# A change to a kernel

A Trainium2 kernel in Tile. Each change is traced through the code before it is run; then its result is given, and at the end why.

## The reference

~~~python
import jax, jax.numpy as jnp
from jax import lax
import numpy as np
D_MODEL = 1024
BATCH = 1
SEQ = 2048
DEPTH = 1
CHUNK = 64
POOL_WIDTH = D_MODEL // 2
POOL_GROUPS = 4
POOL_GROUP_DIM = POOL_WIDTH // POOL_GROUPS
POOL_WINDOWS = (2, 4, 8, 16)
CONV_WIDTH = D_MODEL // 2
CONV_K = 31
D_FF = 4 * D_MODEL
IN_COLS = POOL_WIDTH + 2 * CONV_WIDTH + 2 * D_MODEL
EPS = 1e-6
kernel_name = "hybrid_pool_conformer_conv_gated_block"
def rmsnorm(x, g):
    xf = x.astype(jnp.float32)
    y = xf * lax.rsqrt(jnp.mean(xf * xf, axis=-1, keepdims=True) + EPS)
    return (y * g.astype(jnp.float32)).astype(x.dtype)
def layernorm(x, g, b):
    xf = x.astype(jnp.float32)
    mu = jnp.mean(xf, axis=-1, keepdims=True)
    var = jnp.mean(jnp.square(xf - mu), axis=-1, keepdims=True)
    y = (xf - mu) * lax.rsqrt(var + EPS)
    return (y * g.astype(jnp.float32) + b.astype(jnp.float32)).astype(x.dtype)
def trailing_mean_minus_self(u, window):
    uf = u.astype(jnp.float32)
    c = jnp.cumsum(uf, axis=1)
    c_prev = jnp.pad(c, ((0, 0), (window, 0), (0, 0)))[:, : u.shape[1], :]
    count = jnp.minimum(jnp.arange(1, u.shape[1] + 1, dtype=jnp.float32), float(window))
    mean = (c - c_prev) / count[None, :, None]
    return (mean - uf).astype(u.dtype)
def pool_mixer(u, pool_w, pool_scale, w_pool_out):
    groups = jnp.split(u, POOL_GROUPS, axis=-1)
    pooled = jnp.stack([trailing_mean_minus_self(g, w) for g, w in zip(groups, POOL_WINDOWS)], axis=2)
    mixed = jnp.einsum('bsgc,gcd->bsgd', pooled, pool_w)
    mixed = mixed.reshape(u.shape) * pool_scale
    return mixed @ w_pool_out
def conformer_conv(glu_in, conv_w, conv_b, ln_g, ln_b, w_conv_out):
    a, gate = jnp.split(glu_in, 2, axis=-1)
    v = a * jax.nn.sigmoid(gate)
    rhs = conv_w.astype(v.dtype)[:, None, :]
    v = lax.conv_general_dilated(v, rhs, window_strides=(1,), padding=[(CONV_K - 1, 0)],
                                 dimension_numbers=('NWC', 'WIO', 'NWC'),
                                 feature_group_count=CONV_WIDTH) + conv_b
    v = layernorm(v, ln_g, ln_b)
    v = jax.nn.silu(v)
    return v @ w_conv_out
def setup_inputs(seed: int = 0) -> dict:
    key = jax.random.key(seed)
    ks = jax.random.split(key, 20)
    L, D = DEPTH, D_MODEL
    nrm = lambda k, shape, fan_in: jax.random.normal(k, shape, jnp.float32) * (fan_in ** -0.5)
    gain = lambda k, shape: 1.0 + 0.05 * jax.random.normal(k, shape, jnp.float32)
    return {
        "x": jax.random.normal(ks[0], (BATCH, SEQ, D), jnp.float32),
        "norm_mix_pre": gain(ks[1], (L, D)),
        "w_in": nrm(ks[2], (L, D, IN_COLS), D),
        "pool_w": nrm(ks[3], (L, POOL_GROUPS, POOL_GROUP_DIM, POOL_GROUP_DIM), POOL_GROUP_DIM),
        "pool_scale": gain(ks[4], (L, POOL_WIDTH)),
        "w_pool_out": nrm(ks[5], (L, POOL_WIDTH, D), POOL_WIDTH),
        "conv_w": nrm(ks[6], (L, CONV_K, CONV_WIDTH), CONV_K),
        "conv_b": 0.02 * jax.random.normal(ks[7], (L, CONV_WIDTH), jnp.float32),
        "conv_ln_g": gain(ks[8], (L, CONV_WIDTH)),
        "conv_ln_b": 0.02 * jax.random.normal(ks[9], (L, CONV_WIDTH), jnp.float32),
        "w_conv_out": nrm(ks[10], (L, CONV_WIDTH, D), CONV_WIDTH),
        "w_o": nrm(ks[11], (L, D, D), D),
        "norm_mix_post": gain(ks[12], (L, D)),
        "norm_mlp_pre": gain(ks[13], (L, D)),
        "w_up": nrm(ks[14], (L, D, D_FF), D),
        "w_down": nrm(ks[15], (L, D_FF, D), D_FF),
        "norm_mlp_post": gain(ks[16], (L, D)),
    }
def reference(x, norm_mix_pre, w_in, pool_w, pool_scale, w_pool_out, conv_w, conv_b,
              conv_ln_g, conv_ln_b, w_conv_out, w_o, norm_mix_post, norm_mlp_pre,
              w_up, w_down, norm_mlp_post):
    for l in range(DEPTH):
        h = rmsnorm(x, norm_mix_pre[l])
        proj = h @ w_in[l]
        u_pool, u_glu, g_a, g_b = jnp.split(
            proj, [POOL_WIDTH, POOL_WIDTH + 2 * CONV_WIDTH, POOL_WIDTH + 2 * CONV_WIDTH + D_MODEL], axis=-1)
        branch_a = pool_mixer(u_pool, pool_w[l], pool_scale[l], w_pool_out[l])
        branch_b = conformer_conv(u_glu, conv_w[l], conv_b[l], conv_ln_g[l], conv_ln_b[l], w_conv_out[l])
        merged = jax.nn.sigmoid(g_a) * branch_a + jax.nn.sigmoid(g_b) * branch_b
        x = x + rmsnorm(merged @ w_o[l], norm_mix_post[l])
        h = rmsnorm(x, norm_mlp_pre[l])
        f = jnp.square(jax.nn.relu(h @ w_up[l])) @ w_down[l]
        x = x + rmsnorm(f, norm_mlp_post[l])
    return x
_drawn_inputs = setup_inputs
def setup_inputs(seed=0):
    import zlib
    import numpy as np
    out = dict(_drawn_inputs(seed))
    spreads = {}
    factors = {'conv_b': 3.583, 'conv_ln_b': 6.818}
    for name, (base, spread) in spreads.items():
        noise = np.random.default_rng([zlib.crc32(name.encode()), seed]).standard_normal(out[name].shape)
        drawn = base * np.exp(spread * noise) if base else spread * noise
        out[name] = __import__('jax').numpy.asarray(drawn.astype(out[name].dtype))
    for name, factor in factors.items():
        out[name] = (out[name] * factor).astype(out[name].dtype)
    return out
~~~

## The kernel

This version passes the check below. Parts that the changes do not touch are left out, as marked.

~~~python
from contextlib import ExitStack, contextmanager, nullcontext
import concourse.bass as bass
import concourse.tile as tile
from concourse import mybir
from concourse._compat import with_exitstack
from concourse.masks import make_identity
F32 = mybir.dt.float32
F32R = mybir.dt.float32r
I32 = mybir.dt.int32
AF = mybir.ActivationFunctionType
ALU = mybir.AluOpType
NOSYNC = mybir.DependencyInfo(mybir.DependencyClass.NoSync, mybir.DependencyReason.SCHED_ONLY)
P = 128
D = 1024
SEQ = 2048
T = 512
TB = 1024
NB = SEQ // TB
DC = D // P
CPS = DC // 2
CW = 512
CC = CW // P
TAPS = 31
DFF = 4096
SLABS = DFF // D
WINDOWS = (2, 4, 8, 16)
HALO = 16
EPS = 1e-6
AHEAD = 260
URGENT = 1500
SQ = 2.0**-24
MAGIC = float(0x5F3759DF)
C_PRE = 0
C_PSC = 8
C_CB = 12
C_LG = 16
C_LB = 20
C_POST = 24
C_MPRE = 32
C_MPOST = 40
C_CNT = 48
C_CW = C_CNT + 4 * HALO
NCONST = C_CW + CC * TAPS
GLU, POOL, GA, GB = (((4, 2), (5, 3)), ((0, 1),), ((6, 8), (7, 9)), ((10, 12), (11, 13)))
# ... lines 45 to 50 stand in the diff
    return ap.bitcast(F32)
@with_exitstack
def block_kernel(
    ctx: ExitStack,
    tc: tile.TileContext,
    xt: bass.AP,
    w_in: bass.AP,
    w_pool: bass.AP,
    w_po: bass.AP,
    w_co: bass.AP,
    w_o: bass.AP,
    w_up: bass.AP,
    w_down: bass.AP,
    params: bass.AP,
    out: bass.AP,
):
    nc = tc.nc
    def pool(name, bufs, stack=ctx, **kw):
        return stack.enter_context(tc.tile_pool(name=name, bufs=bufs, **kw))
    PS = dict(space=bass.MemoryType.PSUM)
    p_const = pool("const", 1)
    p_dram = pool("dram", 1, space=bass.MemoryType.DRAM)
    p_sm = pool("psm", 2)
    p_wr = pool("pwr", 4)
    p_ws = pool("pws", 2)
    p_wh = pool("pwh", 3)
    p_wl = pool("pwl", 3)
    ps_mm = pool("psmm", 3, **PS)
    ps_rb = pool("psrb", 2, **PS)
    seq = [0]
    def nm(s):
        seq[0] += 1
        return f"{s}_{seq[0]}"
    def mk(pl, tag, dt=F32, shape=(P, TB)):
        return pl.tile(list(shape), dt, tag=tag, name=nm(tag))
    def dram(tag, shape=(P, TB), dt=F32):
        return p_dram.tile(list(shape), dt, tag=nm(tag), name=nm(tag))
    def two(ap):
        return ap.rearrange("p (c t) -> p c t", c=2)
    def per_token(ap):
        return ap.unsqueeze(1).to_broadcast([P, 2, T])
    def add(o, a, b):
        return nc.vector.tensor_tensor(o, a, b, op=ALU.add)
# ... lines 94 to 107 left out
    def ordered(i):
        to = marks.get(mybir.EngineType.PE)
        if to is not None:
# ... lines 111 to 126 left out
    def behind():
        traced = nc.cur_bb.bb.instructions
        last, at = traced[-1], dict(marks)
        yield
        start = next(k for k in reversed(range(len(traced))) if traced[k] is last) + 1
        for i in traced[start:]:
            to = at.get(i.engine, at.get(mybir.EngineType.PE))
            if to is not None:
                tc.add_manual_dep(i, to.name, NOSYNC, reason="background")
# ... lines 136 to 145 left out
    def clear_halos():
        zero = mk(p_ws, "ws")[:, : TAPS - 1]
        nc.gpsimd.memset(zero, 0.0)
        for c in range(CC):
            aside(vd[c][:, : TAPS - 1], zero)
            aside(ud[c][:, :HALO], zero[:, :HALO])
# ... lines 152 to 168 left out
    def split_w(src, n=TB, low=None, home=None):
# ... lines 170 to 172 left out
        if low is None:
# ... lines 174 to 178 left out
    def load_w(src, key):
        with tc.high_priority(offset=ahead[0]):
# ... lines 181 to 183 left out
            w = split_w(raw) if known is None else None
            if key is None:
                return w
        if w is None:
            with tc.high_priority(offset=260):
                w = split_w(raw, low=known)
        if known is None:
# ... lines 191 to 194 left out
    def flush():
# ... lines 196 to 198 left out
        later.clear()
# ... lines 200 to 203 left out
    def matmuls(ps, w, at, rhs, start=True, stop=True, main=True):
        order = passes(len(rhs))
        for n, (wp, k, xp) in enumerate(order):
# ... lines 207 to 229 left out
    def spans(ps):
        if isinstance(ps, tuple):
            return [(slice(q * T, (q + 1) * T), p) for q, p in enumerate(ps)]
        return [(slice(0, TB), ps)]
    def weight_parts(src, key, b, keep, raw):
# ... lines 235 to 265 left out
        def part(i):
            with tc.high_priority(offset=ahead[0]):
# ... lines 268 to 272 left out
            with tc.high_priority(offset=40):
                t = source(i)
                w = raw.pop(("w", i), None)
                if w is None and not ((key, i, "low") in kept and b):
                    w = split_w(t)
            if w is None:
                with tc.high_priority(offset=80):
# ... lines 280 to 286 left out
    def token_parts(ops, raw, pl, tag, tmp, order=(1, 2, 5, 6, 3, 7, 4)):
# ... lines 288 to 331 left out
    class Octet:
# ... lines 333 to 345 left out
        def run(self, i, then, bg):
            w, cells = self.w.pop(i, None) or self.weight(i), self.parts.need(i)
            if then is not None:
                self.parts.need(then)
            acc = {1: "x", 2: "z", 6: "x", 5: "y", 7: "x", 3: "y", 4: "x"}[i]
            if i in (1, 2, 5):
                self.ps[acc] = psum(self.lab)
            ps = self.ps[acc]
            product(ps, w, cells, start=i in (1, 2, 5), stop=i in (2, 3, 4))
            flush()
            if i == 1:
                self.s1 = self.held(ps)
                if self.s2 is not None:
                    self.sink(0, 0, self.s2, self.s1)
            elif i == 2 and self.s1 is None:
                self.s2 = self.held(ps)
            elif i == 2:
                self.sink(0, 0, ps, self.s1)
            elif i == 6:
                self.s6 = self.held(ps)
            elif i == 5:
                self.s5 = self.held(ps)
            elif i == 7:
                self.sink(1, 1, ps, self.s5)
            elif i == 3:
                self.sink(0, 1, ps, self.s6)
            else:
                self.sink(1, 0, ps, None)
            bg()
    LOOK, NORM = (4, 4, 4, 2, 2, 2, 2, 2, 2), (0, 1)
    class Plain:
# ... lines 377 to 382 left out
        def part(self, job):
            t, k = job[1:]
            return (8, 3)[k] if t else ("u", k)
        def weight(self, m, t, k):
            q = 2 * m + k
            low = kept.get((self.key, (1, 2, "21", 4)[q], "low")) if t else None
            with tc.high_priority(offset=URGENT if not t else ahead[0]):
                if q not in self.raw:
                    self.get(q)
                w = split_w(self.raw.pop(q), low=low)
            if not t:
                kept[self.key, (1, 2, "21", 4)[q], "low"] = o = dram("kept")
                aside(o, f32(w[1]))
            return w
        def prepare(self, *job):
            self.w[job] = self.weight(*job)
        def run(self, job, then, bg):
            m, t, k = job
            w = self.w.pop(job, None) or self.weight(*job)
            cells = self.parts.need(self.part(job))
            if then is not None:
                self.parts.need(then)
            if k == 0:
                self.ps = psum(self.lab)
            product(self.ps, w, cells, start=k == 0, stop=k == 1)
            flush()
            bg()
            if k and t:
                self.sink(m, t, self.ps, None)
            elif k:
                self.block[m] = tr()
                mark(nc.scalar.copy(self.block[m], self.ps))
        def norm(self, m):
            o = self.block[m]
            mul(two(o), two(o), per_token(r0[0]))
            self.sink(m, 0, o, None)
    def run_first(o, p, bg, dve):
        jobs = [(o, (m, 1, k)) for m in (0, 1) for k in (0, 1)]
        jobs += [(p, i) for i in (5, 6, 3, 7, 4)]
        for n, (u, i) in enumerate(jobs[:-1]):
            v, j = jobs[min(n + LOOK[n], len(jobs) - 1)]
            u.run(i, v.part(j) if v is o else j, bg)
            if n in NORM:
# ... lines 426 to 440 stand in the diff
    def root_acc(st, ss, inv_n, at=0, start=None, stop=True):
        for g in range(G):
            nc.tensor.matmul(
                st[:, at + g : at + g + 1], ss[:, g * P : (g + 1) * P], inv_n,
                start=start is None or (start and g == 0), stop=stop, skip_group_check=True,
            )
    def root_psum():
        return mk(ps_rb, "rb", F32, (P, T))
    def idle(n, tile, to=None):
        for k in range(n):
            i = nc.tensor.matmul(
                tile.rearrange("p (g q) -> p g q", g=G),
                ones, ones.unsqueeze(1).to_broadcast([P, G, P]), start=True, stop=True,
            ).ins
            if to is not None and k == 0:
                tc.add_manual_dep(i, to.name, NOSYNC, reason="in order")
        return tile
    def root_pe(*ss, inv_n):
        st = root_psum()
        for t, s in enumerate(ss):
            root_acc(st, s, inv_n, t * G)
        return st[:, : len(ss) * G]
    def root_dve(st, q=None):
        n = st.shape[1]
        def sm(tag, dt=F32):
            return small(tag, n, dt)
        a = sm("sa")
        if q is None:
            nc.vector.tensor_scalar(a, st, EPS, None, op0=ALU.add)
        else:
            t = sm("s1")
            mul(t, st, q)
            t2 = sm("s2")
            mul(t2, t, q)
            nc.vector.tensor_scalar(a, t2, SQ**-2, EPS, op0=ALU.mult, op1=ALU.add)
        y = sm("sy", I32)
        nc.vector.tensor_scalar(y, a.bitcast(I32), -0.5, MAGIC, op0=ALU.mult, op1=ALU.add)
        y = f32(y)
        def step(op, x, c, z, tag, o=ALU.mult):
            r = sm(tag)
            nc.vector.scalar_tensor_tensor(r, x, c, z, op0=op, op1=o)
            return r
        h = sm("s1")
# ... lines 484 to 492 left out
        if q is not None:
# ... lines 494 to 518 left out
    def spread_dve(y, tmp):
# ... lines 520 to 523 left out
        if tmp is None:
            return yh, yl
        dg = mk(*tmp, F32R)
        for i, part in enumerate((yh, yl)):
# ... lines 528 to 542 left out
    def spread_pe(dg, w=None, order=False):
# ... lines 544 to 554 left out
        for i in (0, 1):
            nc.tensor.matmul(
                rb, ones if w is None else w, dg[:, i * T : (i + 1) * T],
# ... lines 558 to 560 left out
    def spread_now(st, tmp):
        with tc.high_priority(offset=URGENT):
            return spread_pe(spread_dve(root_dve(st), tmp))
    def spread_steps(y, tmp, lag, got):
        halves = range(y.shape[1] // G)
        dgs = [spread_dve(y[:, t * G : (t + 1) * G], tmp) for t in halves]
        yield lag
        for t in halves:
# ... lines 569 to 573 left out
    class Squares:
        def __init__(self, tmp):
            self.tmp, self.ss = tmp, None
        def add(self, src, scale=1.0, own=False):
            sq = src if own else mk(*self.tmp)
            nc.scalar.activation(sq, src, AF.Square, scale=scale)
            if self.ss is None:
# ... lines 581 to 591 left out
    early = ExitStack()
    p_pw = pool("ppw", 1, early)
    p_y = pool("py", 1, early)
    p_ss = pool("pss", 1, early)
    p_v = pool("pv", 2, early)
# ... lines 597 to 624 left out
    def first_half(o):
        with tc.high_priority(offset=URGENT):
# ... lines 627 to 665 left out
    def first_parts(ops, cells):
        for k in (0, 1):
            ops["u", k] = []
            for j in (0, 1):
                c = 2 * k + j
                hi, lo = mk(*BIG, F32R), mk(*BIG, F32R)
                with tc.high_priority(offset=URGENT):
# ... lines 673 to 707 left out
    def block_out(a, b):
        if b is None:
# ... lines 710 to 713 left out
    def glu(b, parts):
        def one(u):
            sg = {}
            def sink(m, t, ps, s):
                g = block_out(ps, s)
                if m == 0:
                    sg[t] = g if s is not None else tr()
                    mark(nc.scalar.activation(sg[t], g, AF.Sigmoid))
                else:
                    sg[t, 1] = g
                if t in sg and (t, 1) in sg:
                    o = sg[t]
                    mul(o, o, sg[t, 1])
                    for i in (0, 1):
                        at = TAPS - 1 + b * TB + t * T
                        load(vd[2 * u + i][:, at : at + T], o[:, i * T : (i + 1) * T])
            if u == 0 and b == 0:
                return Plain(w_in[0], ("glu", 0), parts, sink, "glu")
            return Octet(w_in, u, b, parts, sink, "glu", "sums")
        return [one(0), one(1)]
    def pool_in(b, parts):
        def sink(m, t, ps, s):
            o = block_out(ps, s)
            if o is ps:
# ... lines 738 to 743 left out
    def gate(b, parts, at, to, lab, keep):
        def one(u):
            def sink(m, t, ps, s):
                g = block_out(ps, s)
                o = tr() if g is ps else g
                mark(nc.scalar.activation(o, g, AF.Sigmoid))
                store(to[b, u + 2 * m, t], o)
            return Octet(w_in, at + u, b, parts, sink, lab, keep)
        return [one(0), one(1)]
    sums, done = {}, set()
    def conv_steps(b, groups, ahead=True):
# ... lines 755 to 759 left out
        for c in groups:
            if v is None:
# ... lines 762 to 786 left out
    def norm_steps(b, lag):
# ... lines 788 to 818 left out
        halves = [ss[:, t * T : (t + 1) * T] for t in (0, 1)]
        def got(t, rb):
            nc.scalar.copy(r[:, t * T : (t + 1) * T], rb)
        yield from inv_rms_steps(halves, inv_c, TR, lag, got)
# ... lines 823 to 843 left out
        raw = mk(p_wr, "wr")[:, :CW]
# ... lines 845 to 896 left out
    def fetch(d, b):
        with tc.high_priority(offset=60):
# ... lines 899 to 906 left out
    def ahead_by_one(keys, fetch_one, n=1):
        coming = []
        for i, k in enumerate(keys):
# ... lines 910 to 912 left out
    def branch_a(b, mixed, bg):
        def gate_of(k):
            sg = tr()
            with tc.high_priority(offset=150) if b else nullcontext():
# ... lines 917 to 919 left out
        for (c, t), sg in ahead_by_one(keys, gate_of, 2):
# ... lines 921 to 927 left out
            with tc.high_priority(offset=URGENT):
                mark(mul(sg, ps, sg))
            load(mad[b, c, t], sg)
            bg()
    def merge(b, bg, made=none):
        z = fetch(zd, b)
        merged = {}
        def gate_of(k):
            sg, ma = tr(), tr()
            with tc.high_priority(offset=100) if b else nullcontext():
# ... lines 938 to 941 left out
        for (c, t), (sg, ma) in ahead_by_one(keys, gate_of, 1 + b):
# ... lines 943 to 957 left out
            bg()
        return merged
    q2, floors = {}, {}
    def out_proj(b, merged, halves, bg, made, early=none):
        o, x, rbs = {}, {}, {}
        chain = None
        def make(c, t):
            mul(two(o[c, t]), two(o[c, t]), per_token(rbs[t]))
            add(x[c, t], x[c, t], o[c, t])
            aside(x1d[b, c, t], x[c, t])
            gained(o[c, t], x[c, t], C_MPRE, c)
            return o[c, t]
        raw = lazily(make)
        for ts in halves:
            sq = {t: Squares(TR) for t in ts}
            for c in range(CPS):
                ws = [load_w(w_o[c % 2, 2 * (c // 2) + i], ("wo", c, i)) for i in (0, 1)]
                for t in ts:
                    ps = psum("wo")
                    for i in (0, 1):
                        for k in (0, 1):
                            i_mm = matmuls(
                                ps[:, i * T : (i + 1) * T], ws[k], 4 * i,
                                cell_rhs([merged[2 * k + j, t] for j in (0, 1)]),
                                start=k == 0, stop=k == 1,
                            )
                    mark(i_mm)
                    flush()
                    o[c, t] = mk(*BIG)
                    sq[t].add(ps)
                    gained(o[c, t], ps, C_POST, c)
                    bg()
                    if (c, t) == (1, 1):
                        early()
                    if chain is not None:
                        with behind():
                            if next(chain, 0) == 0 and c >= 2:
                                made(raw, 2)
            for t in ts:
                for c in range(CPS):
                    x[c, t] = mk(*BIG)
                    aside(x[c, t], xt[b, c, t])
            def roots(ts=ts, sq=sq):
                def got(k, rb):
# ... lines 1002 to 1007 stand in the diff
                    next(g)
                yield 1
                drain(g)
            chain = roots()
        return chain
    WO = tuple((o, i) for i in ((1, 2),) for o in (0, 1) for i in (1, 2))
    WO += tuple((o, i) for i in (6, 7, 4, 5, 3) for o in (0, 1))
    def merged_parts(ops, cells):
        raw = lambda c, t: cells[c, t]
        t1, t2 = {}, {}
        def minus(a, b, home=TR):
            o = mk(*home)
            sub(o, a, b)
            return o
        def part(i, j, x):
            ops.setdefault(i, []).append(split(x, *BIG))
        J = (0, 1)
        for j in J:
            part(1, j, raw(j, 0))
            yield
        for j in J:
            t1[j] = minus(raw(j, 1), raw(j, 0), BIG)
        yield
        for j in J:
            part(2, j, raw(2 + j, 0))
            yield
        for j in J:
            t2[j] = minus(raw(2 + j, 1), t1[j], BIG)
            part(6, j, t2[j])
            yield
        for j in J:
            part(7, j, minus(raw(2 + j, 1), raw(j, 1)))
            yield
        for j in J:
            part(4, j, minus(raw(2 + j, 0), t2[j]))
            yield
        for j in J:
            part(5, j, t1[j])
            yield
        for j in J:
            part(3, j, raw(2 + j, 1))
            yield
    def out_weights(u):
# ... lines 1051 to 1072 left out
        def part(i):
            with tc.high_priority(offset=AHEAD):
# ... lines 1075 to 1077 left out
    def out_proj_2(b, cells, made):
# ... lines 1079 to 1088 left out
        raw = lazily(make)
# ... lines 1090 to 1092 left out
        def sink(c, t, p, s):
            o[c, t] = mk(*BIG)
            if s is not None:
                with tc.high_priority(offset=300):
# ... lines 1097 to 1104 left out
        def roots(t):
            def got(_, rb):
                rbs[t] = rb
            with tc.high_priority(offset=URGENT):
# ... lines 1109 to 1115 left out
        for n, (u, i) in enumerate(WO):
# ... lines 1117 to 1142 left out
            with behind():
# ... lines 1144 to 1148 left out
    def mlp_scale(b, buf):
        st = None
        for t in (0, 1):
# ... lines 1152 to 1162 left out
            if st is None:
# ... lines 1164 to 1178 left out
    def mlp_up(b, parts):
        def one(u):
            f, other = {}, {}
            late = (b and u >= 2) or u >= 4
            def fetch_other():
                h = u - SLABS
                for k, at in (
                    (("T3", (1, h, (0, 0))), ("T2", (1, h, "T1")), ("T4", (0, u, (0, 0))))
                    if u >= SLABS else (("T1", (0, u, (0, 0))),)
                ):
                    other[k] = fo()
                    load(other[k], fd[at])
            def sink(m, t, ps, s):
                o = tr()
                if s is not None:
                    mark(add(o, ps, s))
                    ps = o
                mark(nc.scalar.activation(o, ps, AF.Relu))
                nc.scalar.activation(o, o, AF.Square)
                f[m, t] = o
                def keep(i, cell, how=load):
                    fd[b, u, i] = dram("fd")
                    how(fd[b, u, i], cell)
                if (m, t) != (0, 1) or not late:
                    keep((m, t), o, store)
                if b and (m, t) == (0, 0):
                    for k, d in other.items():
                        if k == "T4":
                            sub(d, d, other["T2"])
                        else:
                            sub(d, o, d)
                        keep(k, d, aside)
                if len(f) == 3 and (1, 0) not in f:
                    d = tr()
                    sub(d, f[1, 1], f[0, 1])
                    keep("t3", d)
                    if late:
                        sub(f[0, 1], f[0, 1], f[0, 0])
                        keep("t1", f[0, 1])
                    if late:
                        e = f["e"] = tr()
                        add(e, d, f[0, 0])
                        keep("t2", e)
                if late and (m, t) == (1, 0):
                    h = tr()
# ... lines 1224 to 1231 stand in the diff
    class Lane:
        def __init__(self, rate, *gens):
            self.rate, self.gens, self.credit, self.wait = rate, list(gens), 0, 0
        def __call__(self):
            if self.wait:
                self.wait -= 1
                return
            self.credit += self.rate
            while self.credit >= 1 and self.gens:
                self.credit -= 1
                n = next(self.gens[0], 0)
                if n == 0:
                    self.gens.pop(0)
                    self.credit += 1
                elif n:
                    self.wait, self.credit = n - 1, 0
        def empty(self):
            with behind():
                for g in self.gens:
                    drain(g)
            self.gens = []
    lanes = []
    def bg():
        with behind():
            for lane in lanes:
                lane()
    def drain(gen):
        for _ in gen:
            pass
    def empty():
        for lane in lanes:
            lane.empty()
        lanes.clear()
    def run(*octets, **left):
        run_octets([o for group in octets for o in group], bg, **left)
    ahead[0] = 45
    cells0 = lazily(first_cell)
    parts = Parts(lambda ops: first_parts(ops, cells0))
    o1, o2 = glu(0, parts)
    first_half(o1)
    r = mk(p_ss, "r", F32, (P, W))[:, :TB]
    n0, n1 = (FirstNorm(t, r) for t in (0, 1))
    dve = InOrder(mybir.EngineType.DVE)
    def opening():
        act = InOrder(mybir.EngineType.Activation)
        idle(20, root_psum())
        with tc.high_priority(offset=URGENT):
            parts.step()
            o1.prepare(0, 0, 0)
            parts.need(("u", 0))
            parts.need(("u", 1))
            o1.prepare(0, 0, 1)
            n0.squares()
            o1.prepare(1, 0, 0)
            n1.squares()
        dve()
        o1.run((0, 0, 0), None, none)
        o1.run((0, 0, 1), None, none)
        with tc.high_priority(offset=URGENT):
            n0.sums()
            n0.root()
            o1.prepare(1, 0, 1)
            act()
            o2.prepare(1)
        dve()
        o1.run((1, 0, 0), None, none)
        with tc.high_priority(offset=URGENT):
            n0.spread()
            n1.sums()
            cells0(0, 0), cells0(1, 0)
            parts.need(1)
            n1.root()
        r0[0] = n0.r
        dve()
        o1.run((1, 0, 1), None, none)
        with tc.high_priority(offset=URGENT):
            cells0(2, 0), cells0(3, 0)
            parts.need(2)
            o2.prepare(2)
        dve()
        o2.run(1, None, none)
        with tc.high_priority(offset=URGENT):
            n1.spread()
            cells0(0, 1), cells0(1, 1)
            parts.need(8)
        dve()
        o2.run(2, None, none)
        dve.skip()
        with tc.high_priority(offset=URGENT):
            cells0(2, 1), cells0(3, 1)
            parts.need(3)
        dve()
    opening()
    clear_halos()
    tail = Lane(1.9, conv_steps(0, (0,)))
    stats = Lane(1, in_stats(1))
    def then(f, o, at=4):
        was = o.run
        def run(i, *a):
            was(i, *a)
            if i == at:
                f()
        o.run = run
        return o
    def after_glu():
        ahead[0] = AHEAD
        lanes.append(tail)
    def more():
        pool_weight()
        tail.gens.append(chain_of(pool_steps(0, True), conv_steps(0, (1, 2, 3), False)))
        tail.rate = 3
    pi = pool_in(0, parts)[0]
    run_first(o1, then(lambda: lanes.append(stats), then(after_glu, o2, 6)), bg, dve)
    run(
        [then(more, pi)],
        gate(0, parts, 3, sad, "ga", "lows"),
        gate(0, parts, 5, sbd, "gb", "sums"),
        left=o2,
    )
    stats.empty()
    rest = tail.gens
    mixed = fetch(mxd, 0)
    parts = Parts(lambda ops: input_parts(1, ops))
    lanes.clear()
    branch_a(0, mixed, parts.step)
    def marked(gen, k):
        yield from gen
        done.add(k)
    def behind_all(gen, *ks):
        while not done.issuperset(ks):
            yield 1
        yield from gen
    rest = [marked(chain_of(*rest), "conv")]
    lanes += [Lane(4, *rest, marked(norm_steps(0, 1), "norm"))]
    def parting():
        lanes[0].rate = 2.2
    def pooling():
        lanes[0].rate = 2.8
        lanes.append(Lane(1.7, pool_steps(1, False)))
        lanes.append(Lane(1.5, behind_all(conv_steps(1, (0, 1, 2, 3)), "conv", ("windows", 1))))
    pi = pool_in(1, parts)[0]
    g1 = glu(1, parts), gate(1, parts, 3, sad, "ga", "lows")
    run(
        [then(pooling, then(parting, pi, 5))],
# ... lines 1376 to 1379 left out
    conv1 = lanes.pop()
    empty()
    conv1.rate = 0.5
    lanes.append(conv1)
    merged = merge(0, bg)
# ... lines 1385 to 1387 left out
    chain = out_proj(
        0, merged, ((0,), (1,)), bg, parts.some, lambda: fetched.extend(fetch_spread(mxd, 1))
    )
    lanes.clear()
    mixed = fetched
    n = [0]
    def step():
        n[0] += 1
        if n[0] <= 3:
            with behind():
# ... lines 1398 to 1404 left out
    lanes.append(conv1)
# ... lines 1406 to 1432 left out
    def when_idle(gen, n):
        yield n
        yield from gen
    lanes.append(Lane(1, when_idle(level_weights(2, 0, window, lambda: mk(p_y, "y")), 42)))
    def faster():
        conv1.rate = 2.8
    octs = mlp_up(0, parts)
    then(faster, octs[1])
    run(octs)
    empty()
    early.close()
# ... lines 1444 to 1446 left out
    LAST = SLABS - 1
    SHARED, ALONE = (5, 6, 3, 7), (4,)
# ... lines 1449 to 1453 left out
    def weight_down(i, s, o, home=None):
# ... lines 1455 to 1465 left out
        with tc.high_priority(offset=AHEAD):
# ... lines 1467 to 1475 left out
    def token_cells(s, i, b, home=TR, hi_home=BIG):
# ... lines 1477 to 1486 left out
        with tc.high_priority(offset=AHEAD):
            cells = []
            for j in (0, 1):
# ... lines 1490 to 1493 left out
                if m is not None:
# ... lines 1495 to 1510 left out
    def down_product(s, i, b, w, cells):
        first = s == 0 or (s, i, b) == (1, *FILL[1:])
        for o in (0, 1):
# ... lines 1514 to 1520 left out
            bg()
    c00, c01, c11, u = {}, {}, {}, {}
    def last_product(i, o, b, ps):
# ... lines 1524 to 1537 left out
        elif i == 3:
            to(c01[k], c01[k])
            fin[b, 1].ready[o] = c01[k]
        elif i == 7:
            to(u[k], u[k])
            mark(add(c11[k], c11[k], u[k]))
            fin[b, 1].ready[o + 2] = c11[k]
        else:
            to(u[k], u[k])
            fin[b, 0].ready[o + 2] = u[k]
    class Finish:
# ... lines 1549 to 1559 left out
        def steps(self, lag, sooner=0):
            sq = Squares(FO)
            for c in self.order:
                while c not in self.ready:
                    yield 1
                with tc.high_priority(offset=sooner):
                    self.squares(sq, c)
                yield
            with tc.high_priority(offset=sooner):
                ss = sq.total()
            yield 3
            st = root_pe(ss, inv_n=inv_d)
            dg = spread_dve(root_dve(st, q2[self.b, self.t]), FO)
            yield lag
            self.rb = spread_pe(dg)
            yield 1
            for c in self.order:
                y = self.ready[c]
                mul(two(y), two(y), per_token(self.rb))
                nc.gpsimd.dma_start(y, x1d[self.b, c, self.t], accum_op=ALU.add)
                yield
            for c in self.order:
                aside(out[self.b, c, self.t], self.ready[c])
            yield
# ... lines 1584 to 1595 left out
    def at_end(f, w, cells):
# ... lines 1597 to 1628 left out
        def sums(h, parts, st, start, stop):
            for n, part in enumerate(parts):
# ... lines 1631 to 1654 left out
        with tc.high_priority(offset=URGENT):
            for s in range(SLABS):
# ... lines 1657 to 1687 left out
            for k, n in enumerate(f.order[2:]):
# ... lines 1689 to 1697 left out
            for i, queue in enumerate((store, load)):
# ... lines 1699 to 1702 left out
    fin = {(b, t): Finish(b, t) for b in range(NB) for t in (0, 1)}
    jobs = [(s, i, b) for i in SHARED for s in range(SLABS) for b in range(NB)]
    jobs += [(s, i, b) for b in range(NB) for i in ALONE for s in range(SLABS)]
    END = jobs[-SLABS:]
    FILL = (0, SHARED[-1], 0)
    jobs.remove(FILL)
# ... lines 1709 to 1711 left out
    def filler():
        s, i, b = FILL
        cells = fill.pop("cells")
        for o in (0, 1):
# ... lines 1716 to 1722 left out
            bg()
    LEVEL = ORDER
    def level_weight(part, p, n):
        with tc.high_priority(offset=AHEAD):
            t = mk(p_wr, "wr")
            o = {1: 2 * n, 2: 2 * (n + 2), 4: 2 * (n + 2) + 1}.get(p)
            load(t, level[part, p, n] if o is None else w_down[o, part - 1])
            return split_w(t)
    def level_cell(part, p, u):
        cell, T = {1: ((0, 0), "T"), 2: ((1, 0), "V")}[part]
        b, at, k = {
            1: (0, 0, cell), 2: (0, SLABS, cell), 3: (1, SLABS, cell),
            5: (1, 0, T + "1"), 6: (1, SLABS, T + "2"), 7: (1, SLABS, T + "3"),
            4: (1, SLABS, T + "4"),
        }[p]
        return fd[b, u + at, k]
    def level_loads(part, p, homes, units=range(SLABS)):
        with tc.high_priority(offset=AHEAD):
# ... lines 1741 to 1744 left out
    def level_cells():
        def get(u, which):
            b, v = {22: (1, u + SLABS), 12: (1, u), 11: (0, u), 21: (0, u + SLABS)}[which]
# ... lines 1748 to 1758 left out
        for u in range(SLABS):
            there = {}
            for k in NEED:
                if u + 1 < SLABS:
                    there[k] = get(u + 1, k)
                if k == 22:
                    t = mk(*(BIG if u % 2 else FO))
                    sub(t, here[22], here[12])
                    kept_as("V3", u + SLABS, t)
# ... lines 1768 to 1770 left out
                elif k == 11:
                    sub(here[22], here[22], here[12])
                    kept_as("V2", u + SLABS, here[22])
                else:
                    sub(here[21], here[21], here[22])
                    kept_as("V4", u + SLABS, here[21])
                yield
            here = there
    def level_parts(los, sooner=AHEAD):
        with tc.high_priority(offset=sooner):
            return [parted(mk(*BIG, F32R), lo) for lo in los]
    sums_of, taken_of = {}, {}
    def level_product(p, w, cells):
# ... lines 1784 to 1787 left out
        for n in (0, 1):
# ... lines 1789 to 1791 left out
            )
            if n == 0:
                bg()
        with tc.high_priority(offset=AHEAD):
            if p in (1, 5, 6, 4):
                o = taken_of[p] = mk(*BIG)
                mark(nc.scalar.copy(o, ps))
                if p == 4:
                    c00[1, 0] = o
            else:
                of, k = {2: (1, (0, 0)), 7: (5, (1, 1)), 3: (6, (0, 1))}[p]
                c00[k] = taken_of[of]
                mark(add(c00[k], ps, c00[k]))
        bg()
    def level_half(p, n, w, cells):
        a = {1: "x", 2: "z", 6: "x", 7: "x", 4: "x", 5: "y", 3: "y"}[p]
        if p in (1, 2, 5) and n == 0:
            sums_of[a] = psum("down")
        ps = sums_of[a]
        product(
            ps, w, cells, start=p in (1, 2, 5) and n == 0, stop=p in (2, 4, 3) and n == 1
        )
        if n:
            k = {1: (0, 0), 2: (0, 0), 6: (0, 1), 3: (0, 1), 5: (1, 1), 7: (1, 1), 4: (1, 0)}[p]
            with tc.high_priority(offset=AHEAD):
                mark(add(c00[k], c00[k], ps))
            if p in (2, 3, 7, 4):
                fin[k[1], 0].ready[k[0]] = c00[k]
        bg()
    cells = {}
    merged = Parts(lambda ops: merged_parts(ops, cells))
    def made(whole, n):
        cells.update(whole)
        for _ in range(n):
            merged.step()
    cells.update(merge(1, none, made))
    parts = Parts(lambda ops: token_parts(ops, lambda c, t: parts.raw(c, t), *BIG, TR))
    chain = out_proj_2(1, merged, parts.some)
    lanes += [Lane(1, chain)]
    filler()
    octs = mlp_up(1, parts)
    then(lambda: lanes.extend([Lane(1, chain_of(level_weights(1, 0, fo), level_weights(1, 1, fo), scales()))]), octs[1], 1)
    got = []
# ... lines 1835 to 1841 stand in the diff
    here, coming = coming[0], coming[1:]
    for n, p in enumerate(LEVEL):
        with behind():
            if n + 1 < len(LEVEL):
                following = [level_weight(1, LEVEL[n + 1], k) for k in (0, 1)]
                there = level_parts(coming.pop(0))
            else:
                following = [weight_down(jobs[0][1], jobs[0][0], o) for o in (0, 1)]
            if n + 2 < len(LEVEL):
                coming.append(level_loads(1, LEVEL[n + 2], (BIG, TR, BIG, TR, BIG)[n]))
            else:
                coming.append(token_cells(*jobs[n + 2 - len(LEVEL)], BIG))
        level_product(p, w, here)
        w, here = following, there
    HALVES = [(p, n) for p in LEVEL for n in (0, 1)]
    at = next(n for n, job in enumerate(jobs) if job[1] in ALONE)
    PREPARE = (0, 3, 0)
    items = jobs[:at] + HALVES + jobs[at:]
    loads, split_of, weights = {}, {}, {}
    def loads_at(n):
        if n < len(items) and n not in loads:
            loads[n] = True
            if len(items[n]) == 3:
                split_of[n] = token_cells(*items[n], BIG if n < 4 else TR)
            else:
                p, h = items[n]
                loads[n] = level_loads(2, p, BIG if n % 4 < 2 else TR, range(2 * h, 2 * h + 2))
    def parts_at(n):
        if n < len(items) and len(items[n]) == 2 and n not in split_of:
            split_of[n] = level_parts(loads[n])
    for n in range(len(coming)):
        loads[n], split_of[n] = True, coming[n]
    for n, item in enumerate(items[:-SLABS]):
# ... lines 1875 to 1881 stand in the diff
                for k in (n + 1, n + 2):
                    if k not in weights and k < at + len(HALVES):
                        weights[k] = level_weight(2, *items[k])
                for k in range(n + 1, n + 5):
                    if k < at + len(HALVES) + 1:
                        loads_at(k)
                for k in (n + 1, n + 2):
                    parts_at(k)
            level_half(p, h, w, here)
            continue
        s, i, b = item
        if item == (1, 3, 0):
            for o in (0, 1):
                t = fo()
                load(t, fill[o, 0])
                add(u[o, 0], u[o, 0], t)
        if item == PREPARE:
            lanes.append(Lane(1.2, chain_of(level_weights(2, 1, fo), level_cells())))
        if (s, i, b) == (0, ALONE[0], 0):
            lanes.append(Lane(3, fin[0, 0].steps(2, 150)))
        if n and (i in ALONE or b == 0 or (s, i) == FILL[:2]):
            w = [weight_down(i, s, o) for o in (0, 1)]
        here = split_of.pop(n)
        with behind() if n < 8 else nullcontext():
            for k in (n + 1, n + 2):
                loads_at(k)
            if at - 2 <= n < at:
                loads_at(n + 3)
            if n + 1 == at:
                parts_at(at)
                parts_at(at + 1)
                weights[at] = level_weight(2, *items[at])
        down_product(s, i, b, w, here)
    coming = [split_of[n] for n in range(len(items) - SLABS, len(items)) if n in split_of]
    end = []
    lanes.append(Lane(2, fin[1, 0].first_squares()))
    for n, (s, i, b) in enumerate(END):
        if n == 0:
            acc[0, b] = psum("down")
        end.append(coming.pop(0))
        product(acc[0, b], weight_down(i, s, 0), end[n], start=n == 0, stop=s == LAST)
        if n + 2 < SLABS:
            coming.append(token_cells(*END[n + 2]))
# ... lines 1925 to 1927 left out
        bg()
    empty()
    at_end(fin[1, 0], w, end)
def kernel(**inputs):
# ... lines 1932 to 1942 left out
    def octets(w, which):
# ... lines 1944 to 1967 left out
    up_octs = [(4 * s + e, 4 * s + 2 + e) for s in range(SLABS) for e in (0, 1)]
    arrays = {
        "xt": g["x"].reshape(NB, 2, T, CPS, 2, P).transpose(0, 3, 1, 5, 4, 2).reshape(NB, CPS, 2, P, TB),
        "w_in": octets(g["w_in"], IN_OCTS),
# ... lines 1972 to 1974 left out
        "w_o": octets(g["w_o"], ((0, 2), (1, 3))),
        "w_up": octets(g["w_up"], up_octs),
        "w_down": np.concatenate([octets(w, ((0, 2), (1, 3))) for w in g["w_down"].reshape(4, D, D)]),
# ... lines 1978 to 1988 left out
~~~

## The check

Each version is built for the chip and then run in the instruction-level simulator with its race detector on. The run must end, and the outputs must be finite and agree with the reference within bounds. A version can fail by a data race, a semaphore race, a deadlock, NaN or inf, wrong values, a read of memory that it has not written, or a refusal by the build. The simulator fills memory that was never written with NaN and refuses most reads of bytes that still belong to an earlier tile. Tile gives a tile its slot at its first write; tiles of one tag take their slots in the order in which the code first writes them, while other ready work may be reordered; a deadlock over slots is found when the kernel is built.

## Change 1, to the kernel above

~~~diff
--- before.py
+++ after.py
@@ -45,6 +45,7 @@
 IN_OCTS = GLU + POOL + GA + GB
 START = ((0, 1), (0, 2), (1, 2), (1, 1), (0, 5), (0, 6), (0, 3), (0, 7))
 START += ((1, 6), (0, 4), (1, 5), (1, 7), (1, 3), (1, 4))
+START_2 = START[:4] + ((2, 2),) + START[4:]
 ORDER = (1, 2, 6, 5, 7, 3, 4)
 IDLE = (7, 5)
 def f32(ap):
@@ -426,15 +427,17 @@
                 dve.skip()
                 o.norm(NORM.index(n))
                 dve()
-    def run_octets(octets, bg, left=None):
-        jobs = [(octets[k], i) for k, i in START]
-        jobs += [(o, i) for o in octets[2:] for i in ORDER]
-        if left is not None:
-            jobs.insert(1, (left, 4))
+    def run_octets(octets, bg, left=None, start=START):
+        jobs = [(octets[k], i) for k, i in start]
+        jobs += [(o, i) for k, o in enumerate(octets) for i in ORDER if (k, i) not in start]
+        clear = {
+            max(jobs.index((octets[k], i)) for i in (1, 2) if (k, i) in start): octets[k]
+            for k in (1, 2) if (k, 2) in start
+        }
         for n, (o, i) in enumerate(jobs):
             o.run(i, jobs[min(n + (2 if n > 3 else 1), len(jobs) - 1)][1], bg)
-            if (o, i) == (octets[1], 1):
-                o.raw.clear()
+            if n in clear:
+                clear[n].raw.clear()
     G = T // P
     def small(tag, n, dt=F32):
         return mk(p_sm, tag, dt, (P, 2 * G))[:, :n]
@@ -1002,6 +1005,9 @@
                     rbs[ts[k]] = rb
                 with tc.high_priority(offset=URGENT):
                     ss = [sq[t].total() for t in ts]
+                if ts == halves[-1]:
+                    yield 1
+                with tc.high_priority(offset=URGENT):
                     st = root_pe(*ss, inv_n=inv_d)
                     y = root_dve(st)
                     g = spread_steps(y, None, 1, got)
@@ -1224,8 +1230,13 @@
                     sub(h, o, f["e"])
                     keep("t4", h)
             o = Octet(w_up, u, b, parts, sink, "up", "sums" if u < 2 else None)
-            return then(fetch_other, o, 2 if u == 1 else 1) if b else o
-        return [one(u) for u in range(2 * SLABS)]
+            early[u] = fetch_other
+            return o if u == 2 or not b else then(fetch_other, o, 2 if u == 1 else 1)
+        octs, early = [], {}
+        octs += [one(u) for u in range(2 * SLABS)]
+        if b:
+            then(early[2], octs[1], 7)
+        return octs
     def chain_of(*gens):
         for g in gens:
             yield from g
@@ -1835,7 +1846,7 @@
     then(lambda: got.append(level_loads(1, LEVEL[0], BIG)), octs[-1], 5)
     then(lambda: got.append(level_loads(1, LEVEL[1], BIG)), octs[-1], 3)
     then(lambda: got.append(level_parts(got.pop(0), 40)), octs[-1], 7)
-    run(octs)
+    run(octs, start=START_2)
     empty()
     coming = got
     w = [level_weight(1, LEVEL[0], k) for k in (0, 1)]
@@ -1875,7 +1886,7 @@
         if len(item) == 2:
             p, h = item
             if n == at:
-                lanes += [Lane(2, fin[0, 1].steps(2)), Lane(2, when_idle(fin[1, 1].steps(2), 6))]
+                lanes += [Lane(2, fin[0, 1].steps(2), fin[1, 1].steps(2))]
             w = weights.pop(n)
             here = split_of.pop(n)
             with behind():
~~~

### Trace

1. The hunks, in order.
- `START_2`: `START` with `(2, 2)` inserted at index 4.
- `run_octets`: new `start` argument, a filtered job list, a `clear` table for `raw.clear()`. The `left` insertion is removed while the parameter stays. Touches `Octet.ps`, `s1`, `s2`, `raw`, the `ps_mm` pool (3 slots) and every caller of `run`.
- `roots` in `out_proj`: one more `yield 1` for the last half, between `total()` and `root_pe`. Touches `ps_rb`, `rbs`.
- `mlp_up`: `fetch_other` of octet 2 moves to after product 7 of octet 1. Touches `fo()` tiles, `other`, `fd`; a local name `early`.
- `run(octs, start=START_2)` for `mlp_up(1, parts)`.
- The two `Finish` lanes become one lane of two generators.

2. The job list with the default `START`. Octet 0 has 1, 2, 5, 6, 3, 7, 4 in `START`; octet 1 has 2, 1, 6, 5, 7, 3, 4. All seven values of `ORDER` are in `start` for k = 0 and 1, so the filter yields octets 2 and up only, as `octets[2:]` did. For `clear`: k = 1 has `(1, 2)` in `START`, at indices 2 and 3 for products 2 and 1, maximum 3, which is the job `(octets[1], 1)` of the old test. `(2, 2)` is not in `START`, so k = 2 drops out. The default order and clearing point are unchanged.

3. The removed lines `if left is not None: jobs.insert(1, (left, 4))`. Who passes `left`? The first `run(...)` ends with `left=o2`, and `run` forwards it: `run_octets([...], bg, **left)`. The new signature still accepts `left=None`, so the call builds, but the new body never names `left`. Is product 4 of `o2` run elsewhere? `opening` runs `o2.run(1, ...)` and `o2.run(2, ...)`. `run_first` builds `jobs += [(p, i) for i in (5, 6, 3, 7, 4)]` with p = `o2` and loops over `enumerate(jobs[:-1])`: nine jobs, indices 0 to 7 run, index 8, `(o2, 4)`, is left over. `o2` is not among the octets of that `run`, which are `pi` and the two gate pairs. After the change product 4 of `o2` is never traced.

4. What goes with that product. In `Octet.run`, i = 4 falls to `else: self.sink(1, 0, ps, None)`, and it is the one that carries `stop` for accumulator "x". For `o2` (u = 1, b = 0) the glu sink runs by hand:
- i = 1: `s1` held; `s2` is None, no sink.
- i = 2: `sink(0, 0, ...)` sets `sg[0]`.
- i = 5, 6: held.
- i = 3: `sink(0, 1, ...)` sets `sg[1]`; `(1, 1)` not yet in `sg`.
- i = 7: `sink(1, 1, ...)` sets `sg[1, 1]`; the test passes for t = 1, and `vd[2]`, `vd[3]` are written at `at = 30 + 0 + 512 = 542`, columns 542 to 1053.
- i = 4: would set `sg[0, 1]` and write `vd[2]`, `vd[3]` at `at = 30`, columns 30 to 541. This no longer happens.

5. Does another writer cover those columns? `clear_halos` writes `vd[c][:, : TAPS - 1]`, columns 0 to 29. `glu(1, ...)` writes from `30 + 1024 = 1054` up. `o1` has u = 0 and writes `vd[0]`, `vd[1]`. So columns 30 to 541 of `vd[2]` and `vd[3]`, 128 × 512 values each, have no printed writer. They hold the gated values of tokens 0 to 511 for channels 256 to 511.

6. The reader. `more` appends `conv_steps(0, (1, 2, 3), False)`, which covers groups 2 and 3 of block 0. Its body (lines 755 to 786) is left out. The layout of `vd`, a 30-column zero halo followed by tokens, and the 31-tap causal convolution of the reference require columns 0 to 1053 for block 0, the unwritten range included. `vd` is filled by `load` and `aside`, and its allocation is left out; never-written memory holds NaN in the simulator. The values read there go into the tap sums, then the layernorm over all 512 channels in `norm_steps(0, ...)`, so tokens 0 to 541 of branch b depend on them, and from there `merge`, `out_proj` and `out`.

7. Does the missing product stall the build first? `self.ps["x"]` of `o2` is taken at i = 1, read by `held` at 1 and 6 and by the sink at 7; its last accessor is now the read at 7, so its slot frees earlier than before. `sg[0]`, a `tr()` tile, has only its sigmoid write left and frees at once. The group lacks its `stop` matmul; the Trainium skill, page "PSUM — Partial Sum Buffer", states that the last-matmul flag has no observable effect on hardware. `product` and `psum` are left out, so a builder objection cannot be read. Fewer tiles are held, which adds no slot wait. Part 4 is still requested by the gate octets through `parts.need(i)`.

8. `START_2` by hand: (0,1), (0,2), (1,2), (1,1), (2,2), (0,5), ... (1,4), 15 jobs, then octet 2 runs 1, 6, 5, 7, 3, 4. At n = 4, `s1 is None`, so `self.s2 = self.held(ps)`; at its later i = 1, `s2 is not None` gives `sink(0, 0, self.s2, self.s1)`. PSUM at n = 4: "x" of octet 0 and "x" of octet 1 are live, both "z" tiles are read out, and "z" of octet 2 takes the third slot; `held` reads it before (0,5) needs the slot. `clear` is {3: octet 1, 4: octet 2}, the latter because only `(2, 2)` is in `start`. What `raw` and `held` hold is left out; `s2` now lives across ten more jobs, a possible slot pressure that the printed lines do not settle.

9. `fetch_other` for u = 2. `other["T1"]` must exist before `sink(0, 0)` of octet 2, which now fires inside its i = 1 run, at n = 15. `then(early[2], octs[1], 7)` fires at (1,7), n = 12, earlier. It reads `fd[0, 2, (0, 0)]`, written in `mlp_up(0, ...)`. `early` is local to `mlp_up`, bound before `one` is called, so `early.close()` still sees the `ExitStack`.

10. `roots`. For `ts = (0,)` nothing changes. For `ts = (1,)`, the returned chain needs one more `next`. Its consumer (lines 1398 to 1404) is left out apart from `if n[0] <= 3`. The generator has two printed `yield 1`, and after the second comes `drain(g)`: three calls reach the end if no other yield hides there. `ss` is bound before the new yield and read after it.

11. The merged lane. `Lane.__call__` works on `gens[0]` and pops it when `next` returns 0, so `fin[1, 1]` starts after `fin[0, 1]` ends; `empty()` drains whatever remains in order. `ready` of both is filled by `last_product` at i = 3 and 7, in `SHARED`, before `n == at`. The loop `while c not in self.ready` therefore ends.

12. Weighing. The loss of `(o2, 4)` is certain on every schedule and sits in the first block, ahead of steps 8 to 11. A slot deadlock from the longer-lived `s2` or `fo()` tile is only possible, though it would show at build. The unwritten columns were never any earlier tile's bytes as far as printed lines show, so the read should return the NaN fill, with a refused read as the second possibility. The forecast is NaN spreading from `vd[2]` and `vd[3]` through the convolution.

Verdict before the run: it produces NaN or inf (chance of passing: 3 in 100).

### Result

The version produced NaN or inf.

~~~text
NonfiniteError: vd_6_91 has 65536 nan elements, 48.57685009487666%
~~~

## Trying a fix

Steps 3 to 5 found it: `(o2, 4)` is never run, as the new body ignores `left`. The 65536 NaN elements of `vd_6_91` are step 5's 128 × 512; 48.57685 percent makes the total 134912, or 128 × 1054, step 6's columns 0 to 1053.

~~~diff
--- before.py
+++ after.py
@@ -431,4 +431,6 @@
         jobs = [(octets[k], i) for k, i in start]
         jobs += [(o, i) for k, o in enumerate(octets) for i in ORDER if (k, i) not in start]
+        if left is not None:
+            jobs.insert(1, (left, 4))
         clear = {
             max(jobs.index((octets[k], i)) for i in (1, 2) if (k, i) in start): octets[k]
~~~

Product 4 of `o2` runs again at index 1, so its sink fills columns 30 to 541 of `vd[2]` and `vd[3]`. The insertion stands before `clear` is built, so `jobs.index` counts the shifted places and octet 1 is still cleared after its product 1. The patch itself restores the old order. The remaining risk is a second fault that the NaN hid: in `START_2`, the early `fetch_other`, or the extra `yield 1`. That is the smaller weight. Chance of passing: 84 in 100.

The patched version passed the check.

The pass confirms that the deferred product was the fault and that nothing behind the NaN breaks the check; the patched version was not run on a chip. The patch cures the fault: product 4 of `o2` is traced again at its former place. It gives up no part of the change and adds no order beyond the old one. `START_2`, the early `fetch_other`, the extra `yield 1` and the merged lane passed together; none was tested alone.

## Why change 1 failed

The rule comes from the code: each column that the convolution reads needs a writer, so a job that `run_first` defers with `jobs[:-1]` has to be run by a later list. Before the change `jobs.insert(1, (left, 4))` did that. A chip would be harmed too (not run): the convolution would take whatever bytes lay there, and the gated values of tokens 0 to 511 for 256 channels would be missing.

The trace in hindsight. The forecast of NaN was right, though the message names `vd_6_91` itself and shows no spreading through the convolution. Step 3 decided it by following `left=o2` into a body that no longer names `left`, and steps 4 and 5 gave the unwritten columns. Step 6 rested on the left-out `conv_steps` and inferred the range that it reads, which the message confirms. Steps 7, 8 and 10 rested on left-out lines. Step 7 calls `sg[0]` a `tr()` tile, which the printed code does not show: `s` is not None there, so `sg[0]` is `g`, the result of `block_out`, whose body is left out. The first result settles that the build accepts the missing `stop` matmul, that the longer-lived `s2` causes no slot deadlock, and that the read meets the NaN fill. The pass of the patched version settles that the values under `START_2`, the early `fetch_other`, the extra `yield 1` and the merged lane stay within the bounds.

To carry over. When a function that builds a job list is rewritten, check that every parameter left in its signature is still used in the body, and that a job deferred by another function, as `jobs[:-1]` defers one, still runs somewhere.
